# A change to a kernel

A Trainium2 kernel in Tile. Each change is traced through the code before it is run; then its result is given, and at the end why.

## The inputs

From the reference program:

~~~python
D_MODEL = 1024
BATCH = 1
SEQ = 256
DEPTH = 1
EPS = 1e-6
MLA_HEADS = 8
MLA_NOPE = 64
MLA_ROPE = 32
MLA_V = 64
MLA_QK = MLA_NOPE + MLA_ROPE
MLA_Q_LORA = 384
MLA_KV_LORA = 256
ROPE_THETA = 10000.0
Q_BLOCK = 128
GDN_HEADS = 8
GDN_DK = 64
GDN_DV = 64
CONV_WIDTH = 4
CHUNK = 64
MLA_OUT = MLA_HEADS * MLA_V
GDN_OUT = GDN_HEADS * GDN_DV
D_MIX = MLA_OUT + GDN_OUT
IN_SIZES = (MLA_Q_LORA, MLA_KV_LORA, MLA_ROPE,
            GDN_HEADS * GDN_DK, GDN_HEADS * GDN_DK, GDN_HEADS * GDN_DV,
            GDN_HEADS * GDN_DV, GDN_HEADS, GDN_HEADS)
IN_DIM = sum(IN_SIZES)
CONV_CH = 2 * GDN_HEADS * GDN_DK + GDN_HEADS * GDN_DV
N_EXPERTS = 32
TOP_K = 4
D_EXPERT = D_MODEL
SWIGLU_ALPHA = 1.702
SWIGLU_LIMIT = 7.0
EXPERT_BLOCK = 256
kernel_name = 'hybrid_mla_gdn_moe_adaln_block'
~~~

The reference program's inputs, by name, type and shape:

~~~text
x: float32 [1, 256, 1024]
c: float32 [1, 1024]
positions: int32 [1, 256]
ada_w: float32 [1, 1024, 6144]
ada_b: float32 [1, 6144]
norm1_g: float32 [1, 1024]
w_in: float32 [1, 1024, 2736]
q_norm_g: float32 [1, 384]
w_q_b: float32 [1, 384, 768]
kv_norm_g: float32 [1, 256]
w_kv_b: float32 [1, 256, 1024]
mla_out_g: float32 [1, 512]
conv_w: float32 [1, 4, 1536]
A_log: float32 [1, 8]
dt_bias: float32 [1, 8]
gdn_norm_g: float32 [1, 64]
w_out: float32 [1, 1024, 1024]
norm2_g: float32 [1, 1024]
router_w: float32 [1, 1024, 32]
router_b: float32 [1, 32]
w_gate_up: float32 [1, 32, 1024, 2048]
b_gate_up: float32 [1, 32, 2048]
w_down: float32 [1, 32, 1024, 1024]
b_down: float32 [1, 32, 1024]
final_g: float32 [1024]
~~~

## The kernel

This version passes the check below. Parts that the changes do not touch are left out, as marked.

~~~python
import numpy as np
from contextlib import ExitStack
import concourse.bass as bass
import concourse.tile as tile
from concourse import mybir
from concourse._compat import with_exitstack
F32 = mybir.dt.float32
F32R = mybir.dt.float32r
I32 = mybir.dt.int32
BF16 = mybir.dt.bfloat16
AF = mybir.ActivationFunctionType
OP = mybir.AluOpType
AX = mybir.AxisListType
PSUM = bass.MemoryType.PSUM
D = 1024
T = 256
EPS = 1e-6
NE = 32
CAP = 64
BIG = 3.0e38
_COLS = {}
_n = 0
# ... lines 23 to 29 left out
NCONST = _n
# ... lines 31 to 33 left out
    def put(name, a):
        lo, hi = _COLS[name]
        c[:, lo:hi] = a.reshape(128, hi - lo)
# ... lines 37 to 105 left out
class Arena:
    def __init__(self):
        self.holes = []
    def add(self, t, cols):
        self.holes.append((t, 0, cols))
    def alloc(self, n, low=False):
        fit = [h for h in self.holes if h[2] - h[1] >= n]
        if not fit:
            raise MemoryError(f"{n} of {sorted(h[1:] for h in self.holes)}")
        t, lo, hi = min(fit, key=lambda h: h[2] - h[1] if not low else h[1])
        at = lo if low else hi - n
        self.holes.remove((t, lo, hi))
        for h in ((t, lo, at), (t, at + n, hi)):
            if h[2] > h[1]:
                self.holes.append(h)
        return Buf(t, at, n)
    def free(self, *bufs):
        for b in bufs:
            t, lo, hi = b.t, b.at, b.at + b.n
            for h in list(self.holes):
                if h[0] is t and h[2] == lo:
                    lo = h[1]
                    self.holes.remove(h)
                elif h[0] is t and h[1] == hi:
                    hi = h[2]
                    self.holes.remove(h)
            self.holes.append((t, lo, hi))
    def room(self, n):
        return sum((h[2] - h[1]) // n for h in self.holes)
class Buf:
    def __init__(self, t, at, n):
        self.t, self.at, self.n = t, at, n
        self.ap = t[:, at:at + n]
    def __getitem__(self, k):
        return self.ap[k]
    def r(self, *a, **k):
        return self.ap.rearrange(*a, **k)
class Rot:
    def __init__(self, mem, n, bufs):
        self.b = [mem.alloc(n) for _ in range(bufs)]
        self.mem, self.i = mem, 0
    def __call__(self):
        self.i += 1
        return self.b[self.i % len(self.b)].ap
    def free(self):
        self.mem.free(*self.b)
ARENA = 34816
NSLOT = 6
NSMALL = 4062
STATIC = 2
GWAYS = [(0, "P"), (1, "A"), (2, "P"), (3, "A")]
ITEMS = [(r, 0) for r in (0, 1, 6, 7, 8, 9)]
_rest = [r for r in range(10, NE)]
for _r in (2, 3, 4, 5):
    ITEMS += [(_r, 0), (_r, 1)] + [(r, 0) for r in _rest[:5]]
    _rest = _rest[5:]
ITEMS += [(r, 0) for r in _rest]
def plan_chunks():
    use = []
    def add(kind, n):
        use.extend(c for c in ((kind, ITEMS[n][0], k) for k in range(8 if kind == "gu" else 4)) if c not in use)
    for n in range(len(ITEMS) + 1):
        if n < len(ITEMS):
            add("gu", n)
        if n:
            add("dn", n - 1)
    return use
@with_exitstack
def tile_hybrid_layer(ctx: ExitStack, tc: tile.TileContext, A, out: bass.AP, dbg=None, stop=None):
    nc = tc.nc
    dbg = dbg or {}
    def dump(name, t):
        if name in dbg:
            nc.gpsimd.dma_start(dbg[name], t)
    cst = ctx.enter_context(tc.tile_pool(name="cst", bufs=1))
    slots = ctx.enter_context(tc.tile_pool(name="slots", bufs=1))
    ps = ctx.enter_context(tc.tile_pool(name="ps", bufs=1, space=PSUM)).tile([128, 4096], F32, name="ps")
    mem = Arena()
    mem.add(cst.tile([128, ARENA], F32, name="arena"), ARENA)
    al, fr = mem.alloc, mem.free
    def bank(i, n=1):
        return ps[:, 512 * i:512 * (i + n)]
    class Banks:
        def __init__(self, *ids):
            self.ids, self.i = ids, 0
        def __call__(self, name=None):
            self.i += 1
            return bank(self.ids[(self.i - 1) % len(self.ids)])
    smalls = cst.tile([128, NSMALL], F32, name="smalls")
    used = [0]
    def sm(name, n):
        at = used[0]
        used[0] += n
        assert used[0] <= NSMALL
        return smalls[:, at:at + n]
    def c3(name, *shape):
        ap = sm(name, int(np.prod(shape)))
        if len(shape) == 1:
            return ap
        if len(shape) == 2:
            return ap.rearrange("p (a b) -> p a b", a=shape[0])
        return ap.rearrange("p (a b c) -> p a b c", a=shape[0], b=shape[1])
    def bcast_row(ap, n):
        return bass.AP(tensor=ap.tensor, offset=ap.offset, ap=[[0, 128], [1, n]])
    def bc(ap, *shape):
        return ap.to_broadcast([ap.shape[0]] + list(shape))
    V, S, PE, G = nc.vector, nc.scalar, nc.tensor, nc.gpsimd
# ... lines 213 to 215 left out
    def XA(*a, **k):
        if not table:
            return S.activation(*a, **k)
        with tc.issue_after(table[-1].ins):
            return S.activation(*a, **k)
    def rstd(dst, src, scale):
        XA(dst, src, AF.Ln, bias=eps_t, scale=scale)
        XA(dst, dst, AF.Exp, scale=-0.5)
    last_hi = [None]
    def f32(ap):
        return ap.bitcast(F32)
    def mm3(o, a, b, start, stop):
        PE.matmul(o, a[0], b[0], start=start, stop=False, skip_group_check=True)
        PE.matmul(o, a[0], b[1], start=False, stop=False, skip_group_check=True)
        PE.matmul(o, a[1], b[0], start=False, stop=stop, skip_group_check=True)
    def split(hi, lo, src, eng=None):
        last_hi[0] = S.activation(hi, src, AF.Copy)
        (eng or V).tensor_tensor(lo, src, f32(hi), op=OP.subtract)
    cT = sm("cT", 8)
    nc.sync.dma_start(cT, A["c"])
    posi = cst.tile([128, T], I32, name="posi")
    nc.scalar.dma_start(posi, bcast_row(A["positions"], T))
    K = cst.tile([128, NCONST], F32, name="K")
    nc.scalar.dma_start(K[:, 0:129], A["consts"][:, 0:129])
    early = sm("early", 1137)
# ... lines 241 to 249 left out
    GR = [(0, 1), (1, 1), (2, 2), (4, 2), (6, 2)]
# ... lines 251 to 270 left out
    def kc(name):
        lo, hi = _COLS[name]
        return K[:, lo:hi]
# ... lines 274 to 276 left out
    ones = sm("ones", 128)
# ... lines 278 to 285 left out
    def sigm(dst, src):
        XA(dst, src, AF.Exp, scale=-1.0)
        XA(dst, dst, AF.Ln, bias=1.0)
        XA(dst, dst, AF.Exp, scale=-1.0)
# ... lines 290 to 292 left out
    ss1, r1, cs = sm("ss1", 2), sm("r1", 2), sm("cs", 8)
# ... lines 294 to 302 left out
    def rotary():
        V.tensor_copy(kk, posi)
        V.tensor_scalar(ang, kk, kc("freq"), None, op0=OP.mult)
        MAGIC = 12582912.0
        V.tensor_scalar(kk, ang, 0.15915494309189535, MAGIC, op0=OP.mult, op1=OP.add)
        V.tensor_scalar(kk, kk, MAGIC, None, op0=OP.subtract)
# ... lines 309 to 337 left out
    FS = [slots.tile([128, 2048], F32R, name=f"fs{i}", tag=f"slot{i}") for i in range(NSLOT)]
    hH = FS[0].rearrange("p (k t) -> p k t", k=8)
    hL = FS[1].rearrange("p (k t) -> p k t", k=8)
    turn = [0]
    def wslot():
        turn[0] += 1
        return FS[2 + turn[0] % (NSLOT - 2)]
# ... lines 345 to 409 left out
    def load_vz(s, b):
        for w, a in zip(b, range(2)):
            nc.sync.dma_start(w.rearrange("p (k n) -> p k n", k=4),
                              A["w_in"][a * 512:(a + 1) * 512, 1712 + s * 512:2224 + s * 512].rearrange("(k p) n -> p k n", p=128))
        return b
# ... lines 415 to 423 left out
    def conv(ac, src, m):
        S.activation(ac, src, AF.Identity, scale=cwc[:, 3, m:m + 1])
        for s in (1, 2, 3):
            V.scalar_tensor_tensor(ac[:, s:256], src[:, 0:256 - s], cwc[:, 3 - s, m:m + 1], ac[:, s:256], op0=OP.mult, op1=OP.add)
    QNb = al(2048)
    QN = QNb.r("p (m s t) -> p m s t", m=4, s=2)
# ... lines 430 to 463 left out
    V.tensor_scalar(rq, rq, 0.125, None, op0=OP.mult)
# ... lines 465 to 471 left out
    V.tensor_tensor(e2, e2, e1, op=OP.min)
# ... lines 473 to 475 left out
    XA(beta, bv, AF.Exp, scale=-1.0)
    V.tensor_scalar(beta, beta, 1.0, None, op0=OP.add)
    V.reciprocal(beta, beta)
    XA(e2, e2, AF.Ln, bias=1.0)
    V.scalar_tensor_tensor(e2, e1, 0.0, e2, op0=OP.max, op1=OP.add)
# ... lines 481 to 487 left out
    V.tensor_tensor(bhf, bhf, kk2, op=OP.mult)
# ... lines 489 to 506 left out
    def pair():
        b = al(1024)
        return b, [b[:, 0:512], b[:, 512:1024]]
    def h8(ap):
        return ap.rearrange("p (h i) -> p h i", h=8)
    def over(ap):
        return ap[:, None, :].to_broadcast([128, 8, 64])
    def along(ap, n=8):
        return ap[:, :, None].to_broadcast([ap.shape[0], n, 64])
# ... lines 516 to 520 left out
        PE.matmul(p, lt, dM[t], start=True, stop=True)
        XA(decI[t], p, AF.Exp)
        V.tensor_tensor(h8(decI[t]), h8(decI[t]), over(le64), op=OP.mult)
# ... lines 524 to 538 left out
            def m4(ap):
                return ap[:, cl].rearrange("p (m i) -> p m i", m=4)
# ... lines 541 to 547 left out
    VC = VCb.r("p (m t) -> p m t", m=4)
    pv = [bank(4), bank(5)]
    for m in range(4):
        for k in range(8):
            PE.matmul(pv[m // 2][:, (m % 2) * 256:(m % 2) * 256 + 256],
                      vw[k // 4][:, (k % 4) * 512 + m * 128:(k % 4) * 512 + m * 128 + 128], hT[:, k], start=k == 0, stop=k == 7)
    fr(*vwb)
    zw = load_vz(1, [slots.tile([128, 2048], F32, name=f"zs{i}", tag=f"slot{i}") for i in (2, 3)])
    sl = c3("sl", 2, 2)
    tm2 = Rot(mem, 512, 2)
    for t in range(2):
        sq = tm2()
        S.activation(sq[:, 0:384], lat[:, t, 0:384], AF.Square, accum_out=sl[:, t, 0:1])
        sq = tm2()
        S.activation(sq[:, 0:256], lat[:, t, 384:640], AF.Square, accum_out=sl[:, t, 1:2])
    rstd(sl[:, :, 0], sl[:, :, 0], 1.0 / 384)
    rstd(sl[:, :, 1], sl[:, :, 1], 1.0 / 256)
    for t in range(2):
        S.activation(lat[:, t, 0:384], lat[:, t, 0:384], AF.Identity, scale=sl[:, t, 0:1])
        S.activation(lat[:, t, 384:640], lat[:, t, 384:640], AF.Identity, scale=sl[:, t, 1:2])
    lTb = al(1280)
    lT = lTb.r("p (k t) -> p k t", k=5)
    for k in range(5):
        p = M2()
        for t in range(2):
            PE.transpose(p[:, t * 128:(t + 1) * 128], lat[:, t, k * 128:(k + 1) * 128], ident)
        col = qgc[:, k:k + 1] if k < 3 else kgc[:, k - 3:k - 2]
        S.activation(lT[:, k], p[:, 0:256], AF.Identity, scale=col)
    gslot = [slots.tile([128, 2048], F32, name=f"gs{i}", tag=f"slot{i}") for i in range(NSLOT - 2, NSLOT)]
    cols = c3("cols", 3, 8)
    gt1c, sh2c, G2c = cols[:, 0], cols[:, 1], cols[:, 2]
    accs = [al(1024), al(1024)]
    def gemv(pair):
        for k in range(8):
            for s, (v, way) in enumerate(pair):
                b, acc = gslot[s][:, k % 2 * 1024:k % 2 * 1024 + 1024], accs[s].ap
                nc.sync.dma_start(b, A["ada_w"][k * 128:(k + 1) * 128, (2 + v) * 1024:(3 + v) * 1024])
                if way == "P":
                    for j in range(4):
                        PE.matmul(bank(3)[32 * j:32 * j + 32, 0:256], bc(cs[:, k:k + 1], 32), b[:, 256 * j:256 * j + 256],
                                  start=k == 0, stop=k == 7, tile_position=(0, 32 * j))
                elif way == "A":
                    S.activation(b if k else acc, b, AF.Copy, scale=cs[:, k:k + 1])
                    if k:
                        G.tensor_tensor(acc, acc, b, op=OP.add)
                elif k:
                    V.scalar_tensor_tensor(acc, b, cs[:, k:k + 1], acc, op0=OP.mult, op1=OP.add)
                else:
                    V.tensor_scalar(acc, b, cs[:, k:k + 1], None, op0=OP.mult)
        for s, (v, way) in enumerate(pair):
            p, acc = bank(3), accs[s]
            if way == "P":
                S.activation(acc[:, 0:256], p[:, 0:256], AF.Copy)
            if v == 3:
                return s
            if way == "P":
                for i in range(2):
                    PE.transpose(p[:, 256 + i * 128:384 + i * 128], acc[:, i * 128:(i + 1) * 128], ident)
                o = p[:, 256:512:32].rearrange("p (i j) -> p j i", i=2)
            else:
                for m in range(8):
                    PE.matmul(p[:, m:m + 1], acc[:, m * 128:(m + 1) * 128], ones[:, 0:1], start=True, stop=True)
                o = p[:, 0:8].rearrange("p (j i) -> p j i", j=4)
            V.tensor_tensor(cols[:, v].rearrange("p (j i) -> p j i", j=4), o,
                            abc[:, 16 + 8 * v:24 + 8 * v].rearrange("p (j i) -> p j i", j=4), op=OP.add)
    gemv(GWAYS[0:2])
    g16 = "p (g i) -> p g i"
    MDb, TTb, TNb = al(512), al(512), al(512)
    PPb = MDb
    T64b, T64 = pair()
    V.memset(T64b.ap, 0.0)
    MT16, T16 = MTb.r(g16, g=16), T64b.r(g16, g=16)
    for r in range(4):
        rs, cl = slice(32 * r, 32 * r + 32), slice(32 * (r % 2), 32 * (r % 2) + 32)
        for t in range(2):
            hs = slice(8 * t, 8 * t + 8)
            if r % 2:
                S.activation(MDb.r(g16, g=16)[rs, hs], MT16[rs, hs, cl], AF.Copy)
            else:
                V.tensor_copy(MDb.r(g16, g=16)[rs, hs], MT16[rs, hs, cl])
    XXb, off = al(1024), al(512)
    X0b, X1b = Buf(XXb.t, XXb.at, 512), Buf(XXb.t, XXb.at + 512, 512)
    gi = "p (g h i) -> p i h g"
    V.tensor_tensor(X0b.r(g16, g=16), MDb.r(g16, g=16), kc("neg16")[:, None, :].to_broadcast([128, 16, 32]), op=OP.mult)
    G.tensor_tensor(off.r(g16, g=16), MDb.r(g16, g=16), kc("lev16")[:, None, :].to_broadcast([128, 16, 32]), op=OP.mult)
# ... lines 633 to 647 left out
    def diag(o, a, b, t):
        for h in range(8):
            for r in range(4):
                rs, cl = slice(32 * r, 32 * r + 32), slice(256 * t + 32 * h, 256 * t + 32 * h + 32)
                PE.matmul(o[rs, 32 * h:32 * h + 32], a[rs, cl], b[rs, cl], start=True, stop=True, tile_position=(32 * r, 32 * r))
# ... lines 653 to 699 left out
    with tc.issue_after(inv16.ins):
        for t in range(2):
# ... lines 702 to 711 left out
            for q in range(2):
                V.tensor_tensor(Kt[t].rearrange("p (q m d) -> p q m d", q=2, m=4)[:, q],
                                p.rearrange("p (m q d) -> p q m d", m=4, q=2)[:, q],
                                along(etail[:, t, q * 4:q * 4 + 4], 4), op=OP.mult)
    fr(VCb)
    pz2 = [bank(6), bank(7)]
    cH, cL = hH, hL
    zb = al(1024)
    z = zb.r("p (t n) -> p t n", t=2)
    for t in range(2):
        for k in range(8):
            PE.matmul(pz2[t], hT[:, k, t * 128:t * 128 + 128], zw[k // 4][:, (k % 4) * 512:(k % 4) * 512 + 512], start=k == 0, stop=k == 7)
    with tc.issue_after(inv16.ins):
        for t in range(2):
            sg = tv()
            sigm(sg, pz2[t])
            V.tensor_mul(z[:, t], pz2[t], sg)
            G.tensor_tensor(z[:, t].rearrange("p (h d) -> p h d", h=8), z[:, t].rearrange("p (h d) -> p h d", h=8),
                            gg[:, None, :].to_broadcast([128, 8, 64]), op=OP.mult)
    gacc = accs[gemv(GWAYS[2:4])]
    V.scalar_tensor_tensor(G2c, G2c, 1.0, n2c, op0=OP.add, op1=OP.mult)
    rw2 = c3("rw2", 8, NE)
    V.tensor_tensor(rw2, rw, G2c[:, :, None].to_broadcast([128, 8, NE]), op=OP.mult)
    p = bank(3)
    for k in range(8):
        PE.matmul(p[:, 0:NE], bc(sh2c[:, k:k + 1], 128), rw[:, k], start=k == 0, stop=k == 7)
    V.tensor_tensor(rb, rb, p[:, 0:NE], op=OP.add)
    TE = MT
    for t in range(2):
        V.tensor_tensor(h8(TE[t]), h8(T64[t]), along(neg_eg[:, t]), op=OP.mult)
# ... lines 742 to 745 left out
    for n in range(4):
        t, c = divmod(n, 2)
        r = slice(c * 64, c * 64 + 64)
        if n:
            pks = [bank(0), bank(1)]
            for s in range(2):
                for m in range(4):
# ... lines 753 to 756 left out
            V.tensor_copy(kS[r, 0:256], pks[0][r, 0:256])
            S.activation(kS[r, 256:512], pks[1][r, 0:256], AF.Copy)
            for q in range(2):
                V.tensor_tensor(og[t][r, q * 256:(q + 1) * 256].rearrange("p (m i) -> p m i", m=4),
                                pks[q][r, 256:512].rearrange("p (m i) -> p m i", m=4),
                                along(eg[r, t, q * 4:q * 4 + 4], 4), op=OP.mult)
        pu = bank(2)
        for i in range(8):
            cl = slice(i * 64, i * 64 + 64)
            PE.matmul(pu[r, cl], T64[t][r, cl], Vt[t][r, cl], start=True, stop=not n)
            if n:
                PE.matmul(pu[r, cl], TE[t][r, cl], kS[r, cl], start=False, stop=True)
        V.tensor_tensor(h8(vn[t][r]), h8(pu[r]), along(bhf[r, t]), op=OP.mult)
        if n < 3:
            pkv = bank(0)
            for m in range(4):
                for q in range(2):
# ... lines 774 to 798 left out
        def rope(p):
            tm = tm2()
            raw, tm = tm[:, 0:256], tm[:, 256:512]
            S.activation(raw, p[:, 0:256], AF.Copy)
            PE.matmul(p[:, 256:512], kc("rot"), raw, start=True, stop=True)
            V.tensor_mul(raw, raw, cosT)
            V.tensor_mul(tm, p[:, 256:512], sinT)
            return raw, tm
# ... lines 807 to 812 left out
        for i, eng in enumerate((V, G)):
# ... lines 814 to 835 left out
    wob = {}
    fr(hTb)
    wob[2] = al(2048)
    fr(latb, lTb, rtb, csb, wqb_b, wkv_b)
    for k in (3, 0, 1):
        wob[k] = al(2048)
# ... lines 842 to 862 left out
    SC = 96.0 ** -0.5
# ... lines 864 to 867 left out
    sr = Rot(mem, 512, 3)
    ptr = Rot(mem, 512, 2)
    for t in range(2):
        L = 128 * (t + 1)
        for m in range(4):
# ... lines 873 to 881 left out
            for q in range(2):
                XA(s[:, q], pss[:, q], AF.Exp, bias=mx[:, q:q + 1], scale=SC, accum_out=su[:, q:q + 1])
            V.reciprocal(su, su)
            for q in range(2):
                V.tensor_scalar(s[:, q], s[:, q], su[:, q:q + 1], None, op0=OP.mult)
            p = bank(6)
            for q in range(2):
                for b in range(t + 1):
                    PE.transpose(p[:, q * L + b * 128:q * L + b * 128 + 128], s[:, q, b * 128:(b + 1) * 128], ident)
            pt = ptr()[:, 0:2 * L]
            S.activation(pt, p[:, 0:2 * L], AF.Copy)
            po = bank(7)[:, m * 128:(m + 1) * 128]
            for q in range(2):
                h = 2 * m + q
# ... lines 896 to 898 left out
            V.tensor_copy(oT[:, m, t * 128:(t + 1) * 128], po)
    pms = bank(4)[:, 0:256]
    for m in range(4):
        sq = tm2()
        S.activation(sq[:, 0:256], oT[:, m], AF.Square)
        PE.matmul(pms, ones, sq[:, 0:256], start=m == 0, stop=m == 3)
    rm = tm2()[:, 0:256]
    rstd(rm, pms, 1.0 / 512)
    for m in range(4):
        V.scalar_tensor_tensor(oT[:, m], oT[:, m], ogc[:, m:m + 1], rm, op0=OP.mult, op1=OP.mult)
        split(cH[:, m], cL[:, m], oT[:, m])
    pmx = [bank(0), bank(1), bank(2), bank(3)]
    def mix(dc):
        return pmx[dc // 2][:, (dc % 2) * 256:(dc % 2) * 256 + 256]
    wsp = {}
    for i in range(2, NSLOT):
        FS[i] = slots.tile([128, 2048], F32R, name=f"fw{i}", tag=f"slot{i}")
    for k in (4, 5, 6, 7, 0, 1, 2, 3):
        w = wslot()
        split(w[:, 0:1024], w[:, 1024:2048], wob[k // 2][:, (k % 2) * 1024:(k % 2) * 1024 + 1024], G)
        wsp[k] = (w[:, 0:1024], w[:, 1024:2048])
        if k > 3:
            for dc in range(8):
                c = slice(dc * 128, dc * 128 + 128)
                mm3(mix(dc), (wsp[k][0][:, c], wsp[k][1][:, c]), (cH[:, k], cL[:, k]), k == 4 and dc % 2 == 0, False)
    fr(*wob.values())
    x2T = xT
    pl, pq2 = bank(4), bank(5)
    for dc in range(8):
        c = slice(dc * 128, dc * 128 + 128)
        for k in range(4):
            mm3(mix(dc), (wsp[k][0][:, c], wsp[k][1][:, c]), (cH[:, k], cL[:, k]), False, k == 3)
        V.scalar_tensor_tensor(x2T[:, dc], mix(dc), gt1c[:, dc:dc + 1], x2T[:, dc], op0=OP.mult, op1=OP.add)
        sq = t2()[:, 0:256]
        S.activation(sq, x2T[:, dc], AF.Square)
        j = dc % 4
        js = slice(32 * j, 32 * j + 32)
        PE.matmul(pl[js, 0:256], rw2[:, dc], x2T[:, dc], start=dc < 4, stop=dc > 3, tile_position=(0, 32 * j))
        PE.matmul(pq2[js, 0:256], ones[:, 0:32], sq, start=dc < 4, stop=dc > 3, tile_position=(0, 32 * j))
    plS, pqS = t2()[:, 0:256], t2()[:, 0:256]
    S.activation(plS, pl[:, 0:256], AF.Copy)
    V.tensor_copy(pqS, pq2[:, 0:256])
    p = bank(6)
    for t in range(2):
        PE.matmul(p[:, 64 + t:65 + t], pqS[:, t * 128:(t + 1) * 128], kc("rep4")[:, 0:1], start=True, stop=True)
        routed = PE.matmul(p[:, t * NE:(t + 1) * NE], plS[:, t * 128:(t + 1) * 128], kc("rep4"), start=True, stop=True)
    r2 = sm("r2", 2)
    rstd(r2, p[:, 64:66], 1.0 / D)
    lg, l2, M, W = c3("lg", 2, NE), c3("l2", 2, NE), c3("M", 2, NE), c3("W", 2, NE)
    for t in range(2):
        V.scalar_tensor_tensor(lg[:, t], p[:, t * NE:(t + 1) * NE], r2[:, t:t + 1], rb, op0=OP.mult, op1=OP.add)
    bd, gt2, g2b = early[:, 0:1024], K[:, 129:641], al(1024)
    nc.sync.dma_start(bd[NE:2 * NE], A["b_down"])
    nc.sync.dma_start(g2b.ap, bcast_row(A["gt2_b"], D))
    p = bank(7)
    for b in range(2):
        PE.matmul(p, ones, gacc[:, b * 512:(b + 1) * 512], start=True, stop=True)
        V.tensor_tensor(g2b[:, b * 512:(b + 1) * 512], g2b[:, b * 512:(b + 1) * 512], p, op=OP.add)
        G.tensor_copy(gt2[b * 64:b * 64 + 64], g2b[b * 64:b * 64 + 64, b * 512:(b + 1) * 512])
    G.tensor_tensor(bd[NE:2 * NE], bd[NE:2 * NE], g2b[NE:2 * NE], op=OP.mult)
    fr(g2b, *accs)
    sr.free()
    ptr.free()
    t2.free()
    tv.free()
    tm2.free()
    fr(XXb, zb, qhb, khb, vtb, oTb)
    for i in range(NSLOT):
        mem.add(slots.tile([128, 2048], F32, name=f"ws{i}", tag=f"slot{i}"), 2048)
    trib, onesb = K[:, 963:1027].bitcast(BF16), early[:, 1024:1088].bitcast(BF16)
    Mb = early[:, 1088:1120].bitcast(BF16).rearrange("p (t e) -> p t e", t=2)
    G.tensor_copy(trib, tri)
    G.tensor_copy(onesb, ones)
    v8, nm, den = c3("v8", 2, 8), sm("nm", 2), sm("den", 2)
    for t in range(2):
        V.max(v8[:, t], lg[:, t])
    V.tensor_scalar(nm, v8[:, :, 0], -1.0, None, op0=OP.mult)
    V.memset(v8[:, :, 4:8], BIG)
    for t in range(2):
        V.match_replace(l2[:, t], v8[:, t], lg[:, t], -BIG)
    def spin(n, after):
        for _ in range(n):
            with tc.issue_after(after.ins):
                after = PE.matmul(bank(2), ident, bgu, start=True, stop=True)
    spin(2, routed)
    V.tensor_tensor(Mb, l2, lg, op=OP.not_equal)
    pb = Banks(4, 5, 6, 7)
    pp, pq = pb("ppos"), bank(3)
    PE.matmul(pp[:, 0:NE], trib, Mb[:, 0], start=True, stop=True)
    PE.matmul(pp[:, NE:2 * NE], trib, Mb[:, 1], start=True, stop=False)
    spin(1, PE.matmul(pp[:, NE:2 * NE], onesb, Mb[:, 0], start=False, stop=True))
    V.tensor_tensor(M, l2, lg, op=OP.not_equal)
    for t in range(2):
        S.activation(W[:, t], lg[:, t], AF.Exp, bias=nm[:, t:t + 1])
        V.scalar_tensor_tensor(W[:, t], W[:, t], 1.0, M[:, t], op0=OP.mult, op1=OP.mult, accum_out=den[:, t:t + 1])
        V.reciprocal(den[:, t:t + 1], den[:, t:t + 1])
        V.tensor_scalar(W[:, t], W[:, t], den[:, t:t + 1], None, op0=OP.mult)
    for t in range(2):
        PE.matmul(pq[:, 0:NE], onesb, Mb[:, t], start=t == 0, stop=t == 1)
    for t in range(2):
        PE.matmul(pq[0:NE, NE:NE + 1], Mb[:, t], onesb[:, 0:1], start=t == 0, stop=t == 1)
    pw = c3("posw", 2, 2, NE)
    V.scalar_tensor_tensor(pw[:, :, 0], pp[:, 0:2 * NE].rearrange("p (t e) -> p t e", t=2), 1.0, M, op0=OP.add, op1=OP.mult)
    V.tensor_copy(pw[:, :, 1], W)
    px = Banks(0, 1)
    xb = al(2048)
    xt = xb.r("p (t d) -> p t d", t=2)
    for t in range(2):
        for q in range(2):
            p = px()
            for d in range(4):
                PE.transpose(p[:, d * 128:(d + 1) * 128], x2T[:, 4 * q + d, t * 128:(t + 1) * 128], ident)
            S.activation(xt[:, t, q * 512:(q + 1) * 512], p, AF.Copy)
    fr(xTb)
    dump("x2", xt)
    chunks, chunk, last = plan_chunks(), {}, {}
    for n, (r, _) in enumerate(ITEMS):
        last[r] = n
    regs = {}
    def expert(r):
        if r < STATIC:
            return slice(r, r + 1)
        if r not in regs:
            regs[r] = nc.sync.value_load(idx[0:1, r:r + 1], min_val=0, max_val=NE - 1)
        return bass.ds(regs[r], 1)
    def pump(static=False):
        while chunks and mem.room(2048) > 0 and not (static and chunks[0][1] >= STATIC):
            kind, r, k = chunks.pop(0)
            b = al(2048, low=True)
            if kind == "gu":
                nc.sync.dma_start(b.ap, A["w_gate_up"][expert(r), k * 128:(k + 1) * 128, :].rearrange("a p n -> (a p) n"))
            else:
                nc.sync.dma_start(b.r("p (a n) -> p a n", a=2),
                                  A["w_down"][expert(r), k * 256:(k + 1) * 256, :].rearrange("e (a p) n -> p (e a) n", p=128))
            chunk[kind, r, k] = b
    xgb = [al(1024) for _ in range(2)]
    ohb = K[:, 707:963]
    pwb = [al(256) for _ in range(2)]
    pwTr = Rot(mem, 256, 2)
    mt2 = Rot(mem, 512, 4)
    yr = Rot(mem, 512, 2)
    pump(static=True)
    dump("M", M)
    dump("W", W)
    if stop == 'prologue':
        for t in range(2):
            nc.sync.dma_start(out[t * 128:(t + 1) * 128, :], xt[:, t])
        return
    PW, XT, PWT, ACT, YE = {}, {}, {}, {}, {}
    oh = ohb.rearrange("p (t n) -> p t n", t=2)
    def hot(eng, o, r, half, sc):
        for t in range(2):
            at = (posB if half else pos)[:, t, r:r + 1] if r >= STATIC else pw[:, t, 0, r:r + 1]
            eng.tensor_scalar(o[:, t], iota if r >= STATIC else kc("iota1"), at, sc[:, t], op0=OP.is_equal, op1=OP.mult)
    r2t = r2.rearrange("p (t a) -> p t a", t=2)
    def places(b):
        PW[b] = pwb[b % 2].r("p (t n) -> p t n", t=2)
        XT[b] = xgb[b % 2].r("p (k n) -> p k n", k=8)
        for eng, dst in ((V, oh), (G, PW[b])):
            for i, (r, half) in enumerate(ITEMS[2 * b:2 * b + 2]):
                hot(eng, dst[:, :, i * CAP:(i + 1) * CAP], r, half, r2t if eng is V else (wr if r >= STATIC else W)[:, :, r:r + 1])
    def fetch(b, k, o, c):
        for t in range(2):
            PE.matmul(o, xt[:, t, k * 128:(k + 1) * 128], oh[:, t, c], start=t == 0, stop=t == 1)
        S.activation(XT[b][:, k, c], o, AF.Identity, bias=sh2c[:, k:k + 1], scale=G2c[:, k:k + 1])
    def gather(b):
        places(b)
        for q in range(2):
            p = pb("pgx")
            for k in range(4 * q, 4 * q + 4):
                fetch(b, k, p[:, k % 4 * 128:k % 4 * 128 + 128], slice(0, 128))
    def swiglu(pgu):
        gt = mt2()
        V.tensor_scalar(gt, pgu[0], 7.0, None, op0=OP.min)
        sg = mt2()
        S.activation(sg, gt, AF.Sigmoid, scale=1.702)
        up = mt2()
        V.tensor_scalar(up, pgu[1], 7.0, -7.0, op0=OP.min, op1=OP.max)
        V.scalar_tensor_tensor(up, up, 1.0, gt, op0=OP.add, op1=OP.mult)
        V.tensor_mul(up, up, sg)
        return up
    def gate_up(n, before=lambda k: None):
        b, i, e = n // 2, n % 2, ITEMS[n][0]
        xg = XT[b]
        pgu = [pb("pgate"), pb("pup")]
        def four(x, w, start, stop):
            for j in range(4):
                PE.matmul(pgu[j // 2][j % 2 * 64:j % 2 * 64 + 64, :], x(j), w(j), start=start, stop=stop, tile_position=(0, j % 2 * 64))
        for k in range(8):
            before(k)
            w = chunk["gu", e, k]
            four(lambda j: xg[:, k, i * CAP:(i + 1) * CAP], lambda j: w[:, j * 512:(j + 1) * 512], k == 0, k == 7)
            if k == 3:
                four(lambda j: bc(sel[:, j, e:e + 1] if e >= STATIC else ident[:, 32 * j + e:32 * j + e + 1], 64), lambda j: bgu, False, False)
            if n == last[e]:
                fr(w)
                pump()
        ACT[n] = swiglu(pgu)
    def transp(n):
        b, i = n // 2, n % 2
        p = pb("pat")
        for k in range(4):
            PE.transpose(p[:, k * 128:(k + 1) * 128], ACT[n][:, k * 128:(k + 1) * 128], ident)
        at = mt2()
        S.activation(at, p, AF.Copy)
        ACT[n] = at
        if n % 2:
            p = pb("ppw")
            for t in range(2):
                PE.transpose(p[:, t * 128:(t + 1) * 128], PW[b][:, t], ident)
            PWT[n // 2] = pwTr()
            S.activation(PWT[n // 2], p[:, 0:256], AF.Copy)
    def down(n):
        e = ITEMS[n][0]
        at = ACT[n].rearrange("p (q h s) -> p q h s", q=4, h=2)
        p = pb("pdn")
        for f in range(8):
            h, q = divmod(f, 4)
            w = chunk["dn", e, f // 2].r("p (a n) -> p a n", a=2)[:, f % 2]
            for b in range(2):
                PE.matmul(p[b * 64:(b + 1) * 64, :], at[:, q, h], w[:, b * 512:(b + 1) * 512],
                          start=f == 0, stop=f == 7, tile_position=(0, b * 64))
            if f % 2 and n == last[e]:
                fr(chunk["dn", e, f // 2])
                pump()
        if n % 2 == 0:
            YE[n // 2] = [yr(), yr()]
        for b in range(2):
            r = slice(b * 64, b * 64 + 64)
            V.tensor_mul(YE[n // 2][b][n % 2 * 64:n % 2 * 64 + 64], p[r], gt2[r])
    def scatter(m):
        for t in range(2):
            for b in range(2):
                PE.matmul(py[t][b], PWT[m][:, t * 128:(t + 1) * 128], YE[m][b], start=False, stop=False, skip_group_check=True)
    def blocks():
        mr = c3("mr", 2, NE)
        V.tensor_scalar(mr, pos, 0.0, None, op0=OP.is_ge)
        po = pb("poff")
        for t in range(2):
            PE.matmul(po[0:NE, 0:1], mr[:, t], ones[:, 0:1], start=t == 0, stop=t == 1)
        nbt, nb = sm("nbt", 3), sm("nb", 1)
        V.tensor_tensor(nbt[0:NE], po[0:NE, 0:1].to_broadcast([NE, 3]), kc("thr")[0:NE], op=OP.is_gt)
# ... lines 1141 to 1147 left out
        V.tensor_scalar(kb, pos, 64.0, None, op0=OP.is_ge)
# ... lines 1149 to 1151 left out
        V.tensor_scalar(slot1, slot1, 1.0, None, op0=OP.add)
        V.tensor_tensor(ob, kb, kc("passes")[:, None, :].to_broadcast([128, 2, NE]), op=OP.subtract)
        V.tensor_scalar(mr, ob, 0.0, None, op0=OP.is_ge)
        V.tensor_tensor(ob, ob, bfrom[:, None, :].to_broadcast([128, 2, NE]), op=OP.add)
        V.tensor_scalar(ob, ob, 1.0, None, op0=OP.add)
        V.tensor_tensor(ob, ob, mr, op=OP.mult)
        V.tensor_scalar(ob, ob, 1.0, None, op0=OP.subtract)
        brank, boh, bexp = sm("brank", 1), sm("boh", NE), sm("bexp", 1)
        V.tensor_scalar(boh[0:16], bto[0:16], kc("ecol")[0:16], 0.0, op0=OP.is_le, op1=OP.add, accum_out=brank[0:16])
        V.tensor_scalar(boh[0:16], iota[0:16, 0:NE], brank[0:16], None, op0=OP.is_equal)
        PE.matmul(po[0:16, 192:192 + NE], bc(kc("ecol")[0:NE], 16), perm[0:NE], start=True, stop=True)
# ... lines 1163 to 1165 left out
        bidx = cst.tile([1, 17], I32, name="bidx")
# ... lines 1167 to 1171 left out
    NI = len(ITEMS)
    def ranks():
        V.scalar_tensor_tensor(krow, pq[:, 0:NE], 64.0, kc("krow"), op0=OP.mult, op1=OP.add)
        V.scalar_tensor_tensor(kcol[0:NE], pq[0:NE, NE:NE + 1], 64.0, kc("kcol")[0:NE], op0=OP.mult, op1=OP.add)
        V.tensor_scalar(junk[0:NE], krow[0:NE], kcol[0:NE], 0.0, op0=OP.is_gt, op1=OP.add, accum_out=rank[0:NE])
        V.tensor_scalar(perm[0:NE], iota[0:NE, 0:NE], rank[0:NE], None, op0=OP.is_equal)
        pi = pb("pidx")
        PE.matmul(pi[0:1, 0:NE], kc("ecol")[0:NE], perm[0:NE], start=True, stop=True)
        V.tensor_copy(idx, pi[0:1, 0:NE])
    krow, kcol = sm("krow", NE), sm("kcol", 1)
    junk, rank, perm = sm("junk", NE), sm("rank", 1), sm("perm", NE)
    idx = cst.tile([1, NE], I32, name="idx")
    places(0)
    pg = [pb("pgx"), pb("pgx")]
    def fetch1(i, k):
        at = 256 * i + k // 2 * 64
        fetch(0, k, pg[k % 2][:, at:at + 64], slice(i * CAP, (i + 1) * CAP))
    def before(k):
        fetch1(0, k)
        if k:
            fetch1(1, k - 1)
        if k == 1:
            ranks()
    gate_up(0, before)
    fetch1(1, 7)
    pT = pb("ppwT")
    for t in range(2):
        PE.transpose(pT[0:2 * NE, t * 128:(t + 1) * 128], pw[:, t].rearrange("p a e -> p (a e)"), ident)
    pwT = sm("pwT", 256)
    V.tensor_copy(pwT[0:2 * NE], pT[0:2 * NE, 0:256])
    perm2 = sm("perm2", 2 * NE)
    pr = pb("prank")
    PE.matmul(pr[:, 128:128 + NE], kc("rep")[0:NE], perm[0:NE], start=True, stop=True)
# ... lines 1205 to 1217 left out
    V.tensor_tensor(sel, permr[:, None, :].to_broadcast([128, 4, NE]), kc("quart")[:, :, None].to_broadcast([128, 4, NE]), op=OP.mult)
    py = [[bank(2 * t + b) for b in range(2)] for t in range(2)]
    def bias():
        for t in range(2):
            for b in range(2):
                PE.matmul(py[t][b], pwT[NE:2 * NE, t * 128:(t + 1) * 128], bd[NE:2 * NE, b * 512:(b + 1) * 512], start=True, stop=False, skip_group_check=True)
    transp(0)
    for n in range(1, NI + 1):
        if n < NI:
            if n % 2 == 0:
                gather(n // 2)
            gate_up(n)
        if n == 1:
            bias()
        if n == 3:
            bfrom, bto, ob, slot1, bidx, ctr = blocks()
# ... lines 1234 to 1236 left out
        if n % 2 == 0:
            scatter(n // 2 - 1)
    fg = al(1024)
    nc.sync.dma_start(fg.ap, bcast_row(A["final_g"], D))
    def overflow():
        wsl = [al(2048) for _ in range(12)]
# ... lines 1243 to 1246 left out
        pw = pwb[0][:, 0:256].rearrange("p (t a s) -> p t a s", t=2, a=2)
        xg = xgb[0][:, 0:512].rearrange("p (k s) -> p k s", k=8)
        nblocks = nc.values_load(bidx[0:1, 16:17], min_val=0, max_val=16)
        with tc.For_i(0, nblocks, 1) as it:
# ... lines 1251 to 1258 left out
            for t in range(2):
                V.scalar_tensor_tensor(br, bm[:, t], 1.0, slot1[:, t], op0=OP.mult, op1=OP.mult, accum_out=bs[:, t:t + 1])
                V.scalar_tensor_tensor(br, bm[:, t], 1.0, wr[:, t], op0=OP.mult, op1=OP.mult, accum_out=bw[:, t:t + 1])
                V.tensor_scalar(oh[:, t], iota, 1.0, bs[:, t:t + 1], op0=OP.add, op1=OP.is_equal)
                V.tensor_scalar(pw[:, t], oh[:, t, None, :].to_broadcast([128, 2, CAP]), bw[:, t:t + 1], None, op0=OP.mult)
                V.tensor_scalar(oh[:, t], oh[:, t], r2[:, t:t + 1], None, op0=OP.mult)
            V.tensor_scalar(br, bto, ctr, None, op0=OP.is_gt)
            V.scalar_tensor_tensor(br, bfrom, ctr, br, op0=OP.is_le, op1=OP.mult)
            V.scalar_tensor_tensor(br, br, 1.0, permr, op0=OP.mult, op1=OP.mult, accum_out=bsel)
            V.tensor_scalar(bsel4, kc("quart"), bsel, None, op0=OP.mult)
            V.tensor_scalar(ctr, ctr, 1.0, None, op0=OP.add)
# ... lines 1270 to 1273 left out
            for k in range(8):
                S.activation(xg[:, k], p[:, k * 64:(k + 1) * 64], AF.Identity, bias=sh2c[:, k:k + 1], scale=G2c[:, k:k + 1])
            pgu = [pb("pgate"), pb("pup")]
            for a in range(2):
                for h in range(2):
                    j = 2 * a + h
                    o = pgu[a][h * 64:(h + 1) * 64, :]
                    PE.matmul(o, bc(bsel4[:, j:j + 1], 64), bgu, start=True, stop=False, tile_position=(0, h * 64))
                    for k in range(8):
                        PE.matmul(o, xg[:, k], wsl[k][:, j * 512:(j + 1) * 512], start=False, stop=k == 7,
                                  tile_position=(0, h * 64))
            up = swiglu(pgu)
# ... lines 1286 to 1288 left out
            at = mt2()
            S.activation(at, p, AF.Copy)
            at = at.rearrange("p (q h s) -> p q h s", q=4, h=2)
            p = pb("ppw")
            for t in range(2):
                PE.transpose(p[:, t * 128:(t + 1) * 128], pw[:, t].rearrange("p a s -> p (a s)"), ident)
            pt = pwTr()
            S.activation(pt, p[:, 0:256], AF.Copy)
            p = pb("pdn")
            for f in range(8):
                h, q = divmod(f, 4)
                w = wsl[8 + f // 2].r("p (a n) -> p a n", a=2)[:, f % 2]
                for b in range(2):
                    PE.matmul(p[b * 64:(b + 1) * 64, :], at[:, q, h], w[:, b * 512:(b + 1) * 512],
                              start=f == 0, stop=f == 7, tile_position=(0, b * 64))
            ye = yr()
            V.tensor_mul(ye, p, gt2)
            for t in range(2):
                for b in range(2):
                    r = slice(b * 64, b * 64 + 64)
                    PE.matmul(py[t][b], pt[r, t * 128:(t + 1) * 128], ye[r, :], start=False, stop=False, skip_group_check=True)
        fr(*wsl)
    overflow()
    ss3 = sm("ss3", 2)
    with tc.manual_schedule(engines={mybir.EngineType.Activation}):
        S.activation(ss3, ctr.to_broadcast([128, 2]), AF.Square)
        S.preload_act_table_set("natural_log_exp_and_others")
        for t in range(2):
            ot = al(1024)
            xa = xt[:, t]
            V.tensor_add(xa, xa, ps[:, 1024 * t:1024 * t + 1024])
            S.activation(ot.ap, xa, AF.Square, accum_out=ss3[:, t:t + 1])
            rstd(ss3[:, t:t + 1], ss3[:, t:t + 1], 1.0 / D)
            for b in range(2):
                bs = slice(b * 512, (b + 1) * 512)
                V.scalar_tensor_tensor(ot[:, bs], xa[:, bs], ss3[:, t:t + 1], fg[:, bs], op0=OP.mult, op1=OP.mult)
                nc.sync.dma_start(out[t * 128:(t + 1) * 128, bs], ot[:, bs])
def kernel(**inputs):
    import concourse.bacc as _bacc
    from concourse.bass_utils import run_bass_kernel_spmd as _run
    nc = _bacc.Bacc("TRN2", target_bir_lowering=False, num_devices=1)
    arrays, aps = {}, {}
    for name, a in layout(**inputs).items():
        arrays[f"in_{name}_dram"] = a
        aps[name] = nc.dram_tensor(f"in_{name}_dram", a.shape, mybir.dt.from_np(a.dtype), kind="ExternalInput").ap()
    o = nc.dram_tensor("out_0_dram", (T, D), F32, kind="ExternalOutput").ap()
# ... lines 1335 to 1339 left out
~~~

## The check

Each version is built for the chip and then run in the instruction-level simulator with its race detector on. The run must end, and the outputs must be finite and agree with the reference within bounds. A version can fail by a data race, a semaphore race, a deadlock, NaN or inf, wrong values, a read of memory that it has not written, or a refusal by the build. The simulator fills memory that was never written with NaN and refuses most reads of bytes that still belong to an earlier tile. Tile gives a tile its slot at its first write; tiles of one tag take their slots in the order in which the code first writes them, while other ready work may be reordered; a deadlock over slots is found when the kernel is built.

## Change 1, to the kernel above

~~~diff
--- before.py
+++ after.py
@@ -154,6 +154,7 @@
 NSMALL = 4062
 STATIC = 2
 GWAYS = [(0, "P"), (1, "A"), (2, "P"), (3, "A")]
+LAND = list(range(20))
 ITEMS = [(r, 0) for r in (0, 1, 6, 7, 8, 9)]
 _rest = [r for r in range(10, NE)]
 for _r in (2, 3, 4, 5):
@@ -591,9 +592,9 @@
                     if k:
                         G.tensor_tensor(acc, acc, b, op=OP.add)
                 elif k:
-                    V.scalar_tensor_tensor(acc, b, cs[:, k:k + 1], acc, op0=OP.mult, op1=OP.add)
+                    (V if way == "V" else G).scalar_tensor_tensor(acc, b, cs[:, k:k + 1], acc, op0=OP.mult, op1=OP.add)
                 else:
-                    V.tensor_scalar(acc, b, cs[:, k:k + 1], None, op0=OP.mult)
+                    (V if way == "V" else G).tensor_scalar(acc, b, cs[:, k:k + 1], None, op0=OP.mult)
         for s, (v, way) in enumerate(pair):
             p, acc = bank(3), accs[s]
             if way == "P":
@@ -728,7 +729,11 @@
             V.tensor_mul(z[:, t], pz2[t], sg)
             G.tensor_tensor(z[:, t].rearrange("p (h d) -> p h d", h=8), z[:, t].rearrange("p (h d) -> p h d", h=8),
                             gg[:, None, :].to_broadcast([128, 8, 64]), op=OP.mult)
+    rowb = al(1024)
+    nc.sync.dma_start(rowb[0:1], A["gt2_b"])
     gacc = accs[gemv(GWAYS[2:4])]
+    G.tensor_tensor(gacc[0:1], gacc[0:1], rowb[0:1], op=OP.add)
+    fr(rowb)
     V.scalar_tensor_tensor(G2c, G2c, 1.0, n2c, op0=OP.add, op1=OP.mult)
     rw2 = c3("rw2", 8, NE)
     V.tensor_tensor(rw2, rw, G2c[:, :, None].to_broadcast([128, 8, NE]), op=OP.mult)
@@ -911,23 +916,23 @@
     def mix(dc):
         return pmx[dc // 2][:, (dc % 2) * 256:(dc % 2) * 256 + 256]
     wsp = {}
-    for i in range(2, NSLOT):
+    for i in range(2, 5):
         FS[i] = slots.tile([128, 2048], F32R, name=f"fw{i}", tag=f"slot{i}")
-    for k in (4, 5, 6, 7, 0, 1, 2, 3):
-        w = wslot()
-        split(w[:, 0:1024], w[:, 1024:2048], wob[k // 2][:, (k % 2) * 1024:(k % 2) * 1024 + 1024], G)
+    def addend(k, dc, start, stop):
+        c = slice(dc * 128, dc * 128 + 128)
+        mm3(mix(dc), (wsp[k][0][:, c], wsp[k][1][:, c]), (cH[:, k], cL[:, k]), start, stop)
+    for n, k in enumerate((4, 5, 6, 7, 0, 1, 2, 3)):
+        w = FS[2 + n % 3]
+        split(w[:, 0:1024], w[:, 1024:2048], wob[k // 2][:, (k % 2) * 1024:(k % 2) * 1024 + 1024], G if n < 4 else V)
         wsp[k] = (w[:, 0:1024], w[:, 1024:2048])
-        if k > 3:
-            for dc in range(8):
-                c = slice(dc * 128, dc * 128 + 128)
-                mm3(mix(dc), (wsp[k][0][:, c], wsp[k][1][:, c]), (cH[:, k], cL[:, k]), k == 4 and dc % 2 == 0, False)
+        for dc in range(8 if n < 6 else 0):
+            addend(k, dc, n == 0 and dc % 2 == 0, False)
     fr(*wob.values())
     x2T = xT
     pl, pq2 = bank(4), bank(5)
     for dc in range(8):
-        c = slice(dc * 128, dc * 128 + 128)
-        for k in range(4):
-            mm3(mix(dc), (wsp[k][0][:, c], wsp[k][1][:, c]), (cH[:, k], cL[:, k]), False, k == 3)
+        addend(2, dc, False, False)
+        addend(3, dc, False, True)
         V.scalar_tensor_tensor(x2T[:, dc], mix(dc), gt1c[:, dc:dc + 1], x2T[:, dc], op0=OP.mult, op1=OP.add)
         sq = t2()[:, 0:256]
         S.activation(sq, x2T[:, dc], AF.Square)
@@ -947,16 +952,14 @@
     lg, l2, M, W = c3("lg", 2, NE), c3("l2", 2, NE), c3("M", 2, NE), c3("W", 2, NE)
     for t in range(2):
         V.scalar_tensor_tensor(lg[:, t], p[:, t * NE:(t + 1) * NE], r2[:, t:t + 1], rb, op0=OP.mult, op1=OP.add)
-    bd, gt2, g2b = early[:, 0:1024], K[:, 129:641], al(1024)
+    bd, gt2 = early[:, 0:1024], K[:, 129:641]
     nc.sync.dma_start(bd[NE:2 * NE], A["b_down"])
-    nc.sync.dma_start(g2b.ap, bcast_row(A["gt2_b"], D))
-    p = bank(7)
     for b in range(2):
-        PE.matmul(p, ones, gacc[:, b * 512:(b + 1) * 512], start=True, stop=True)
-        V.tensor_tensor(g2b[:, b * 512:(b + 1) * 512], g2b[:, b * 512:(b + 1) * 512], p, op=OP.add)
-        G.tensor_copy(gt2[b * 64:b * 64 + 64], g2b[b * 64:b * 64 + 64, b * 512:(b + 1) * 512])
-    G.tensor_tensor(bd[NE:2 * NE], bd[NE:2 * NE], g2b[NE:2 * NE], op=OP.mult)
-    fr(g2b, *accs)
+        p, c = bank(7), slice(b * 512, (b + 1) * 512)
+        PE.matmul(p, ones, gacc[:, c], start=True, stop=True)
+        S.activation(gt2[b * 64:b * 64 + 64], p[b * 64:b * 64 + 64], AF.Copy)
+        V.tensor_tensor(bd[NE:2 * NE, c], bd[NE:2 * NE, c], p[NE:2 * NE], op=OP.mult)
+    fr(*accs)
     sr.free()
     ptr.free()
     t2.free()
@@ -972,7 +975,6 @@
     v8, nm, den = c3("v8", 2, 8), sm("nm", 2), sm("den", 2)
     for t in range(2):
         V.max(v8[:, t], lg[:, t])
-    V.tensor_scalar(nm, v8[:, :, 0], -1.0, None, op0=OP.mult)
     V.memset(v8[:, :, 4:8], BIG)
     for t in range(2):
         V.match_replace(l2[:, t], v8[:, t], lg[:, t], -BIG)
@@ -988,18 +990,8 @@
     PE.matmul(pp[:, NE:2 * NE], trib, Mb[:, 1], start=True, stop=False)
     spin(1, PE.matmul(pp[:, NE:2 * NE], onesb, Mb[:, 0], start=False, stop=True))
     V.tensor_tensor(M, l2, lg, op=OP.not_equal)
-    for t in range(2):
-        S.activation(W[:, t], lg[:, t], AF.Exp, bias=nm[:, t:t + 1])
-        V.scalar_tensor_tensor(W[:, t], W[:, t], 1.0, M[:, t], op0=OP.mult, op1=OP.mult, accum_out=den[:, t:t + 1])
-        V.reciprocal(den[:, t:t + 1], den[:, t:t + 1])
-        V.tensor_scalar(W[:, t], W[:, t], den[:, t:t + 1], None, op0=OP.mult)
-    for t in range(2):
-        PE.matmul(pq[:, 0:NE], onesb, Mb[:, t], start=t == 0, stop=t == 1)
-    for t in range(2):
-        PE.matmul(pq[0:NE, NE:NE + 1], Mb[:, t], onesb[:, 0:1], start=t == 0, stop=t == 1)
     pw = c3("posw", 2, 2, NE)
     V.scalar_tensor_tensor(pw[:, :, 0], pp[:, 0:2 * NE].rearrange("p (t e) -> p t e", t=2), 1.0, M, op0=OP.add, op1=OP.mult)
-    V.tensor_copy(pw[:, :, 1], W)
     px = Banks(0, 1)
     xb = al(2048)
     xt = xb.r("p (t d) -> p t d", t=2)
@@ -1022,21 +1014,23 @@
             regs[r] = nc.sync.value_load(idx[0:1, r:r + 1], min_val=0, max_val=NE - 1)
         return bass.ds(regs[r], 1)
     def pump(static=False):
-        while chunks and mem.room(2048) > 0 and not (static and chunks[0][1] >= STATIC):
+        free = []
+        while len(free) < len(chunks) and mem.room(2048) > 0 and not (static and chunks[len(free)][1] >= STATIC):
+            free.append(al(2048, low=True))
+        print('FREE',len(free),sorted((h[1],h[2]) for h in mem.holes)) if static else 0
+        for b in [free[i] for i in LAND] if static else free:
             kind, r, k = chunks.pop(0)
-            b = al(2048, low=True)
             if kind == "gu":
                 nc.sync.dma_start(b.ap, A["w_gate_up"][expert(r), k * 128:(k + 1) * 128, :].rearrange("a p n -> (a p) n"))
             else:
                 nc.sync.dma_start(b.r("p (a n) -> p a n", a=2),
                                   A["w_down"][expert(r), k * 256:(k + 1) * 256, :].rearrange("e (a p) n -> p (e a) n", p=128))
             chunk[kind, r, k] = b
-    xgb = [al(1024) for _ in range(2)]
+    xgb = [al(1024)]
     ohb = K[:, 707:963]
     pwb = [al(256) for _ in range(2)]
     pwTr = Rot(mem, 256, 2)
     mt2 = Rot(mem, 512, 4)
-    yr = Rot(mem, 512, 2)
     pump(static=True)
     dump("M", M)
     dump("W", W)
@@ -1051,10 +1045,12 @@
             at = (posB if half else pos)[:, t, r:r + 1] if r >= STATIC else pw[:, t, 0, r:r + 1]
             eng.tensor_scalar(o[:, t], iota if r >= STATIC else kc("iota1"), at, sc[:, t], op0=OP.is_equal, op1=OP.mult)
     r2t = r2.rearrange("p (t a) -> p t a", t=2)
-    def places(b):
+    def places(b, between=lambda: None):
         PW[b] = pwb[b % 2].r("p (t n) -> p t n", t=2)
         XT[b] = xgb[b % 2].r("p (k n) -> p k n", k=8)
         for eng, dst in ((V, oh), (G, PW[b])):
+            if eng is G:
+                between()
             for i, (r, half) in enumerate(ITEMS[2 * b:2 * b + 2]):
                 hot(eng, dst[:, :, i * CAP:(i + 1) * CAP], r, half, r2t if eng is V else (wr if r >= STATIC else W)[:, :, r:r + 1])
     def fetch(b, k, o, c):
@@ -1077,7 +1073,7 @@
         V.scalar_tensor_tensor(up, up, 1.0, gt, op0=OP.add, op1=OP.mult)
         V.tensor_mul(up, up, sg)
         return up
-    def gate_up(n, before=lambda k: None):
+    def gate_up(n, before=lambda k: None, after=lambda k: None):
         b, i, e = n // 2, n % 2, ITEMS[n][0]
         xg = XT[b]
         pgu = [pb("pgate"), pb("pup")]
@@ -1092,6 +1088,7 @@
                 four(lambda j: bc(sel[:, j, e:e + 1] if e >= STATIC else ident[:, 32 * j + e:32 * j + e + 1], 64), lambda j: bgu, False, False)
             if n == last[e]:
                 fr(w)
+                after(k)
                 pump()
         ACT[n] = swiglu(pgu)
     def transp(n):
@@ -1122,7 +1119,7 @@
                 fr(chunk["dn", e, f // 2])
                 pump()
         if n % 2 == 0:
-            YE[n // 2] = [yr(), yr()]
+            YE[n // 2] = [yr[0](), yr[0]()]
         for b in range(2):
             r = slice(b * 64, b * 64 + 64)
             V.tensor_mul(YE[n // 2][b][n % 2 * 64:n % 2 * 64 + 64], p[r], gt2[r])
@@ -1181,7 +1178,19 @@
     krow, kcol = sm("krow", NE), sm("kcol", 1)
     junk, rank, perm = sm("junk", NE), sm("rank", 1), sm("perm", NE)
     idx = cst.tile([1, NE], I32, name="idx")
-    places(0)
+    def weights():
+        V.tensor_scalar(nm, v8[:, :, 0], -1.0, None, op0=OP.mult)
+        for t in range(2):
+            S.activation(W[:, t], lg[:, t], AF.Exp, bias=nm[:, t:t + 1])
+            V.scalar_tensor_tensor(W[:, t], W[:, t], 1.0, M[:, t], op0=OP.mult, op1=OP.mult, accum_out=den[:, t:t + 1])
+            V.reciprocal(den[:, t:t + 1], den[:, t:t + 1])
+            V.tensor_scalar(W[:, t], W[:, t], den[:, t:t + 1], None, op0=OP.mult)
+        for t in range(2):
+            PE.matmul(pq[:, 0:NE], onesb, Mb[:, t], start=t == 0, stop=t == 1)
+        for t in range(2):
+            PE.matmul(pq[0:NE, NE:NE + 1], Mb[:, t], onesb[:, 0:1], start=t == 0, stop=t == 1)
+        V.tensor_copy(pw[:, :, 1], W)
+    places(0, weights)
     pg = [pb("pgx"), pb("pgx")]
     def fetch1(i, k):
         at = 256 * i + k // 2 * 64
@@ -1192,7 +1201,12 @@
             fetch1(1, k - 1)
         if k == 1:
             ranks()
-    gate_up(0, before)
+    def late(k):
+        if k == 7:
+            xgb.append(al(1024))
+            yr.append(Rot(mem, 512, 2))
+    yr = []
+    gate_up(0, before, late)
     fetch1(1, 7)
     pT = pb("ppwT")
     for t in range(2):
@@ -1301,7 +1315,7 @@
                 for b in range(2):
                     PE.matmul(p[b * 64:(b + 1) * 64, :], at[:, q, h], w[:, b * 512:(b + 1) * 512],
                               start=f == 0, stop=f == 7, tile_position=(0, b * 64))
-            ye = yr()
+            ye = yr[0]()
             V.tensor_mul(ye, p, gt2)
             for t in range(2):
                 for b in range(2):
~~~

### Trace

1. The hunks in order:
   - `LAND = list(range(20))` is added.
   - The non-"A", non-"P" gemv ways choose V or G.
   - A 1024-column `rowb` takes the `gt2_b` row and is added into `gacc[0:1]`.
   - The w_out split rotates over three slots (`fw2..fw4`), with six of the eight k accumulated inside the loop.
   - `g2b` goes; `gt2` and `bd` are formed straight from bank 7.
   - `nm`, `W`, the `pq` matmuls and the `pw[:, :, 1]` copy move into `weights()`.
   - `pump` first collects buffers, then issues DMAs in `LAND` order.
   - `xgb` starts with one buffer, and `yr` is made later.
   - `places` gains `between`, `gate_up` gains `after`, and `late` allocates at k = 7.

2. gemv ways. `GWAYS` holds only "P" and "A", so neither edited branch is reached. Closed.

3. `rowb`. Is the bias counted once? `PE.matmul(p, ones, gacc[:, c])` sums 128 partitions, and only row 0 got the bias, so every output row carries it once. The DMA writes `rowb[0:1]` before the G add, and Tile orders the two. Both operands of the add are in SBUF, which is legal for GpSimd. The shape of `A["gt2_b"]` and the holes at that point are set partly in left-out lines, so neither is judged.

4. w_out rotation. n = 0..7 takes slots 2,3,4,2,3,4,2,3 for k = 4,5,6,7,0,1,2,3.
   - At n = 3, slot 2 is overwritten after k = 4's eight addends were issued, so Tile sees the write after the reads.
   - At n = 6 and 7, slots 2 and 3 take k = 2 and 3. Their former holders k = 7 and 0 were consumed at n = 3 and 4. k = 1 in slot 4 was consumed at n = 5.
   - After the loop `addend(2)` and `addend(3)` finish the sum, so all eight k enter exactly once.
   - `start` is true only for n = 0 and even dc, which clears each bank's bits once. The odd dc then finds clear bits and overwrites. That is the first of the two idioms the Trainium skill's PSUM page gives for groups sharing a bank.

   Slot 5 keeps `gs5` until `ws5`, after the last gemv use. Sound.

5. `gt2` and `bd`. ScalarE reads PSUM at partitions 0 or 64 and writes SBUF there. VectorE takes `bd[32:64]` from SBUF and `p[32:64]` from PSUM, which is one PSUM input and legal under the skill's PSUM page. For b = 1 the matmul rewrites bank 7 after both readers, and Tile tracks that. `bd` is written by its DMA first. Closed.

6. `weights()`. Does anything read W, `pq` or `pw[:, :, 1]` before it? `places(0, weights)` runs the V passes with `r2t` and `pw[:, t, 0]`, then `weights`, then the G passes that read W. `ranks()` reads `pq` at k = 1, later. `pT` reads `pw` after `gate_up(0)`. `nm` reads `v8[:, :, 0]`, and the memset touches only columns 4 to 7. `pq` is bank 3, outside the 4..7 rotation and before `bias()` starts `py`. Closed.

7. Static pump: how many chunks does it take? `plan_chunks` adds gu of r = 0 (8), gu of r = 1 (8), dn of r = 0 (4), then gu of `ITEMS[2]`, whose r is 6. The static prefix is therefore 8 + 8 + 4 = 20, matching `range(20)`.

   Columns in memory are 34816 + 6·2048 = 47104, which is 23 units of 2048. Among the printed holders, the old code kept xb 2048, xgb 2048, pwb 512, pwTr 512, mt2 2048 and yr 1024, in all 8192 or 4 units, leaving 19. The new code keeps xb 2048, xgb 1024, pwb 512, pwTr 512 and mt2 2048, in all 6144 or 3 units, leaving 20. With 20 buffers `free[i] for i in LAND` is in range and all 20 static chunks are popped. If some left-out holder remained or holes were split badly, `free[19]` would raise an IndexError while building. Best fit places 1024 + 2·256 + 2·256 as one full 2048, and mt2 as another, so 20 is the reading the printed lines give.

8. Does the one extra chunk shift the later pumps? `gate_up(0)` runs with e = 0, and `last[0]` is 0, so each k does `fr(w)`, `after(k)`, `pump()`.
   - Old order, k = 0: 19 chunks had been issued, so `pump()` took the twentieth, dn 0 k = 3, which uses `slice(r, r + 1)`. At k = 1 `before(1)` called `ranks()`, and then `pump()` took gu 6 k = 0.
   - New order, k = 0: `before(0)` does only `fetch1(0, 0)`. The matmuls read `chunk["gu", 0, 0]`, `fr(w)` returns 2048 columns, and `late(0)` does nothing. `pump()` then finds room ≥ 1 and `chunks[0]` = ("gu", 6, 0). It calls `expert(6)`; 6 ≥ STATIC and `regs` is empty, so `nc.sync.value_load(idx[0:1, 6:7], min_val=0, max_val=NE - 1)` is traced here.

9. Who writes `idx` before that? It is `cst.tile([1, NE], I32, name="idx")`, made just before `weights`. The only printed write is `V.tensor_copy(idx, pi[0:1, 0:NE])` inside `ranks()`, called at `if k == 1`, one iteration later. `pump(static=True)` does not read it. Could Tile's reordering save it? Tile derives dependencies from program order, so the load precedes the copy as a read before a write, and the copy would have to follow it. The tile has no first write at that load and so no defined bytes. The register for rank 6 would come from unwritten memory. This is met on every schedule.

10. `late` at k = 7. The freed 2048 gives 1024 for the second `xgb` and 2·512 for `yr`, an exact fit. `xgb[1]` is first used by `gather(1)` at n = 2, and `yr[0]` at `down(0)`, both later. `overflow` uses `xgb[0]` and `yr[0]`. Sound.

11. Weighing. The rotation, the moved weights and the new bias path hold on the printed lines. The twentieth static chunk moves the first indexed fetch from k = 1 to k = 0, ahead of `ranks()`, so `idx` is read before any write. That is certain given 20 buffers; with fewer, the build would stop on the list index instead. The forecast is a read of never-written memory, with a build refusal as the lesser possibility.

Verdict before the run: it reads memory that it has not written, or goes out of bounds (chance of passing: 5 in 100).

### Result

The version read memory that it had not written, or went out of bounds.

~~~text
RuntimeError: Attempt to read data for sbuf tensor idx_2167 (id: 29) accessed memory that's uninitialized
~~~

## Why change 1 failed

Another version passed the same check. Against the failing version:

~~~diff
--- before.py
+++ after.py
@@ -1017,7 +1017,6 @@
         free = []
         while len(free) < len(chunks) and mem.room(2048) > 0 and not (static and chunks[len(free)][1] >= STATIC):
             free.append(al(2048, low=True))
-        print('FREE',len(free),sorted((h[1],h[2]) for h in mem.holes)) if static else 0
         for b in [free[i] for i in LAND] if static else free:
             kind, r, k = chunks.pop(0)
             if kind == "gu":
@@ -1199,7 +1198,7 @@
         fetch1(0, k)
         if k:
             fetch1(1, k - 1)
-        if k == 1:
+        if k == 0:
             ranks()
     def late(k):
         if k == 7:
~~~

The message names `idx`, which the printed code writes only with `V.tensor_copy(idx, pi[0:1, 0:NE])` in `ranks()`. The failing version calls `ranks()` under `if k == 1`.

Smaller holders before `pump(static=True)` (one `xgb` buffer, no `yr`) and `LAND` of 20 entries mean the static pump issues all 20 chunks that stand ahead of rank 6's first: 8 + 8 gate/up of ranks 0 and 1 and 4 down of rank 0. In `gate_up(0)`, at k = 0, `fr(w)` frees 2048 columns and `pump()` pops the first chunk of rank 6. `expert(6)` then traces `nc.sync.value_load(idx[0:1, 6:7], ...)`, one iteration before `ranks()`. In program order the load precedes the only write, so no dependency makes it wait for that write, and the simulator finds `idx` uninitialized.

The deciding rule is from the code and the message: a read traced before the tile's first write gets no value from it.

The repair's `if k == 0` puts `ranks()` in `before(0)`, ahead of that `pump()`; this cures the order. Dropping the `print` has no bearing.

Nothing in the code would put the write ahead of the load on a chip either, so the register would not hold the index that `ranks()` computes, and rank 6's weights could be those of a wrong expert. This was not run on a chip.

The trace in hindsight. Steps 8 and 9 decided it: the twentieth static chunk makes the k = 0 pump take rank 6's first chunk before `ranks()`. The result settles step 7's doubt: the build got past `free[i] for i in LAND`, so at least 20 buffers were found, a count that had rested partly on left-out allocations. In the original, step 8's count of 19 is likewise inferred from the printed holders; there the k = 0 pump would take the twentieth chunk, rank 0's last down chunk, which needs no `idx`. Step 3 left the `gt2_b` shape and space open; the passing version keeps those lines.

To carry over. When a change lets a prefetch loop start with more free buffers, recount which item each later call pops, and check that the first item needing a computed index is traced after the instruction that writes that index.
